# A change to a kernel

A Trainium2 kernel in raw Bass. Each change is traced through the code before it is run; then its result is given, and at the end why.

## The inputs

From the reference program:

~~~python
D_MODEL = 1024
BATCH = 1
SEQ = 512
DEPTH = 2
DA_HEADS = 4
DA_QK_DIM = 64
DA_V_DIM = 2 * DA_QK_DIM
DA_QK_WIDTH = DA_HEADS * 2 * DA_QK_DIM
DA_WIDTH = DA_HEADS * DA_V_DIM
ROPE_THETA = 500000.0
ROT_DIM = DA_QK_DIM // 4
Q_BLOCK = 128
HG_HEADS = 4
HG_K_DIM = 128
HG_V_DIM = 128
HG_K_WIDTH = HG_HEADS * HG_K_DIM
HG_V_WIDTH = HG_HEADS * HG_V_DIM
HG_CHUNK = 64
FFN_HIDDEN = -(-8 * D_MODEL // (3 * 256)) * 256
NORM_EPS = 1e-6
IN_SIZES = (DA_QK_WIDTH, DA_QK_WIDTH, DA_WIDTH,
            HG_K_WIDTH, HG_K_WIDTH, HG_K_WIDTH, HG_V_WIDTH, HG_V_WIDTH,
            D_MODEL, D_MODEL)
IN_WIDTH = sum(IN_SIZES)
DEPTH_2 = 1
N_Q_HEADS = 8
N_KV_HEADS = 2
HEAD_DIM = 64
Q_GROUP = N_Q_HEADS // N_KV_HEADS
ATTN_WIDTH = N_Q_HEADS * HEAD_DIM
KV_WIDTH = N_KV_HEADS * HEAD_DIM
WINDOW = 128
BLOCK = 128
N_BUCKETS = 32
MAX_DISTANCE = 128
NEG_INF = -1e30
SSM_WIDTH = D_MODEL // 2
SSM_GROUP = 16
SSM_GROUPS = SSM_WIDTH // SSM_GROUP
SSM_STATE = 64
DT_MIN = 1e-3
def setup_inputs(seed=0):
    out = dict(first_inputs(seed))
    for name, value in second_inputs(seed + 1).items():
        if name != "x":
            out[name + "_2"] = value
    return out
def setup_inputs(seed=0):
    import zlib
    import numpy as np
    out = dict(_drawn_inputs(seed))
    spreads = {}
    factors = {'da_norm': 3.727,
     'hg_norm': 6.02,
     'ffn_norm': 2.699,
     'sinks_2': 8.0,
     'lam_re_2': 64.0,
     'b_re_2': 3.062,
     'b_im_2': 3.071,
     'c_re_2': 3.086,
     'c_im_2': 3.091}
    for name, (base, spread) in spreads.items():
        noise = np.random.default_rng([zlib.crc32(name.encode()), seed]).standard_normal(out[name].shape)
        drawn = base * np.exp(spread * noise) if base else spread * noise
        out[name] = __import__('jax').numpy.asarray(drawn.astype(out[name].dtype))
    for name, factor in factors.items():
        out[name] = (out[name] * factor).astype(out[name].dtype)
    return out
~~~

## The kernel

This version passes the check below. Parts that the changes do not touch are left out, as marked.

~~~python
import math
from contextlib import ExitStack
import numpy as np
import concourse.bass as bass
from concourse import mybir
F32 = mybir.dt.float32
F32R = mybir.dt.float32r
I32 = mybir.dt.int32
U8 = mybir.dt.uint8
ALU = mybir.AluOpType
ACT = mybir.ActivationFunctionType
AX = mybir.AxisListType
ds = bass.ds
P = 128
D = 1024
S = 512
KD = D // P
TB = S // P
DEPTH = 2
HEADS = 4
BW = HEADS * P
FT = -(-8 * D // (3 * 256)) * 2
EPS = 1e-6
UC = 256
UNIT = KD * UC
C_AQ, C_AK, C_AV, C_BQ, C_BFF, C_BFB, C_BI, C_BG, C_GA, C_GB = (
    0, 512, 1024, 1536, 2048, 2560, 3072, 3584, 4096, 5120)
WIN_RUNS = [(C_BFF, 2), (C_BQ, 1), (C_BI, 1), (C_AQ, 3), (C_GA, 4), (C_BG, 1)]
U_BFF, U_BQ, U_BI, U_ATT, U_GATES, U_BG, U_WA, U_WB, U_WO, U_GU, U_DN, U_LAYER = (
    0, 2, 3, 4, 7, 11, 12, 13, 14, 16, 27, 33)
J_WA, J_WB, J_WO, J_GU, J_DN, J_LAYER = 12, 14, 16, 18, 29, 31
QH, KVH, HD = 8, 2, 64
D_FF = 4 * D
GROUPS, GC, NS = 32, 16, 64
PAIRS = GROUPS // 2
CT = 8
CH = S // CT
NEG = -1e30
U_SECOND = 27
C2_Q, C2_K, C2_V, C2_U, C2_GA, C2_GB = 0, 512, 640, 768, 1280, 2304
TWO_PI = 2 * math.pi
PI_HI = 6.28125
PI_MID = float(np.float32(np.floor((TWO_PI - PI_HI) * 2**21) / 2**21))
PI_LO = float(np.float32(TWO_PI - PI_HI - PI_MID))
GELU = 2 * math.sqrt(2 / math.pi)
ROUND = 1.5 * 2**23
PI_MAX = 3.1415925
R_ATTN, R_FFN, R_DA, R_HG, R_LB, R_FINAL, R_PRE2, R_POST2, R_MPRE2, R_MPOST2, R_ALL = (
    0, 16, 32, 40, 48, 64, 72, 80, 88, 96, 104)
L_ATTN, L_FFN, L_DA, L_HG, L_LB, L_OMLB, L_NLAM, L_ALL = 0, 8, 16, 20, 24, 32, 40, 41
KB = 1024
class Signal:
    def __init__(self, sem, per_layer=0, credit=0):
        self.sem, self.per, self.credit = sem, per_layer, credit
    def at(self, layer, k):
        return layer * self.per + (k + self.credit)
def step(m, s, k):
    return m + (s + k) // 2, (s + k) % 2
def lam_init(layer):
    return 0.8 - 0.6 * math.exp(-0.3 * layer)
def t5_bucket(d, buckets=32, most=128):
    exact = buckets // 2
    if d < exact:
        return d
    f = np.float32(np.log(np.float32(d) / np.float32(exact))) / np.float32(math.log(most / exact))
    return min(exact + int(np.float32(f) * np.float32(buckets - exact)), buckets - 1)
def build_kernel(nc, io):
    with ExitStack() as ctx:
        build_in(nc, io, ctx)
def build_in(nc, io, ctx):
    def sb(name, shape, dt=F32):
        return ctx.enter_context(nc.sbuf_tensor(name, shape, dt))
    def sem(name, per_layer=0, credit=0):
        return Signal(ctx.enter_context(nc.semaphore(name)), per_layer, credit)
    xT = sb("xT", [P, KD, S])
# ... lines 76 to 101 left out
    ARENA = 107 * KB
    base = nc.sbuf_base
    sb("arena", [P, ARENA // 4])
    def at(name, kb, shape, dt=F32):
        n = 4 * int(np.prod(shape[1:])) if dt != U8 else int(np.prod(shape[1:]))
        assert kb * KB + n <= ARENA, name
        return nc.alloc_sbuf_tensor_at(name, shape, dt, offset=base + int(kb * KB))
# ... lines 109 to 156 left out
    g2a = at("g2a", 12, [P, KD, S])
    g2b = at("g2b", 28, [P, KD, S])
    uc = at("uc", 44, [P, GROUPS, 4, GC])
    U = at("U", 60, [P, GROUPS, CH])
    Wt = at("Wt", 68, [P, 2, PAIRS, CT + 1, GC])
    Et = at("Et", 44, [P, 2, PAIRS, CT, GC])
    wt_tmp = at("wt_tmp", 25, [P, PAIRS, CT + 1, GC])
    bias = at("bias", 86.5, [P, QH, 2 * P])
    k_pad = at("k_pad", 86.5, [P, CT, 2 * P])
    him = at("him", 86.5, [P, PAIRS, CH])
    b_re, b_im = at("b_re", 94.5, [P, PAIRS, GC]), at("b_im", 95.5, [P, PAIRS, GC])
    c_tok = at("c_tok", 96.5, [P, 2, 4, 2, NS])
    c_t = at("c_t", 100.5, [P, 2, PAIRS, GC])
    e_tmp = at("e_tmp", 94.5, [P, PAIRS, CT, GC])
    lg = at("lg", 94.5, [P, 4, 2 * P])
    pT = at("pT", 98.5, [P, 2, 4 * P])
    rot = at("rot", 94.5, [P, 2, PAIRS, CH])
    bb = at("bb", 102.5, [P, 2, PAIRS, GC])
    rot_tmp = at("rot_tmp", 102.5, [P, 2, PAIRS, CH // 2])
    hre = at("hre", 102.5, [P, PAIRS, CH])
# ... lines 177 to 187 left out
    s_tmp = at("s_tmp", 44, [P, 3, PAIRS, CH])
    yt = at("yt", 44, [CH, CT, GROUPS * GC])
    z2 = at("z2", 60, [P, 4, S])
    z_w = at("z_w", 44, [P, 2, 4, S])
    Win = nc.alloc_sbuf_tensor_at("Win", [P, 2, PAIRS, P], F32, offset=h_hi_at)
    Toep = nc.alloc_sbuf_tensor_at("Toep", [P, GROUPS, P], F32, offset=h_lo_at)
    z_hi = at("z_hi", 68, [P, 4, S], F32R)
    z_lo = at("z_lo", 76, [P, 4, S], F32R)
# ... lines 196 to 208 left out
    t5_dram = nc.dram_tensor("t5_dram", (QH, 3 * P), F32, kind="Internal").ap()
    psG = ctx.enter_context(nc.psum_tensor("psG", [P, 4, S], F32))
    psH = ctx.enter_context(nc.psum_tensor("psH", [P, 4, S], F32))
    DNORMS = 2
    NT = 2 * KD + HEADS
# ... lines 214 to 223 left out
    x_tr = sem("x_tr")
    x_cp = sem("x_cp")
# ... lines 226 to 230 left out
    x_done = sem("x_done", 2 * KD, credit=KD)
# ... lines 232 to 267 left out
    def w_src(m, s, src, eng):
        eng.wait_ge(lo_done.sem, m * 2 + (s + 1))
        k, c = src.shape[1], src.shape[2]
        dst = raw[:, s, 0:k * c].rearrange("p (k c) -> p k c", k=k)
        for half in (slice(0, 64), slice(64, P)):
            eng.dma_start(dst[half], src[half]).then_inc(raw_in[s].sem, 16)
    def split_hi(act, m, s):
        act.wait_ge(raw_in[s].sem, m * 32 + 32)
        act.wait_ge(tick.sem, m * 4 + (2 * s + 2))
        act.copy(w_hi[:, s, :], raw[:, s, :]).then_inc(hi_done.sem, 1)
    def T(m, s, half):
        return m * 4 + (2 * s + 1 + half + tick.credit)
    def triple(pe, out, a_hi, a_lo, b_hi, b_lo, first, last):
        pe.matmul(out, a_hi, b_hi, start=first, stop=False)
        pe.matmul(out, a_hi, b_lo, start=False, stop=False)
        return pe.matmul(out, a_lo, b_hi, start=False, stop=last)
    def unit_ready(pe, m, s):
        pe.wait_ge(lo_done.sem, m * 2 + (s + 1 + lo_done.credit))
    def bank_ready(pe, jm, b):
        pe.wait_ge(psum_free[b].sem, jm + 1)
    def pe_feature(pe, m, s, jm, b, x_hi, x_lo, k_wait=None, tiles=(0, 1)):
# ... lines 289 to 301 left out
    def pe_token(pe, m, s, jm, b):
        unit_ready(pe, m, s)
        bank_ready(pe, jm, b)
        wh = w_hi[:, s, :].rearrange("p (k c) -> p k c", k=KD)
        wl = w_lo[:, s, :].rearrange("p (k c) -> p k c", k=KD)
        for t in range(TB):
            for k in range(KD):
                c = slice(t * P, (t + 1) * P)
                out = psG[:, 2 * b + t // 2, (t % 2) * UC:(t % 2 + 1) * UC]
                mm = triple(pe, out, h_hi[:, k, c], h_lo[:, k, c], wh[:, k, :], wl[:, k, :], k == 0, k == KD - 1)
            if t % 2:
                mm.then_inc(tick.sem, 1)
# ... lines 314 to 326 left out
    def square_pair(act, layer, i, pair, src):
        two = slice(2 * pair, 2 * pair + 2)
        act.activation(h_tmp[:, two, :], src[:, two, :], ACT.Square).then_inc(d_sq.sem, 1)
    def sum_pair(pe, layer, i, pair):
        pe.wait_ge(d_sq.sem, d_sq.at(layer, 4 * i + pair + 1))
        for k in (2 * pair, 2 * pair + 1):
            mm = pe.matmul(psH[:, 0, :], ones[:, 0:1].broadcast_to([P, P]), h_tmp[:, k, :],
                           start=k == 0, stop=k == KD - 1)
        if pair == 3:
            mm.then_inc(d_ss.sem, 1)
    def rms_act(act, layer, i):
        act.wait_ge(d_ss.sem, d_ss.at(layer, i + 1))
        act.activation(rms[:, :], psH[:, 0, :], ACT.Sqrt, scale=1.0 / D, bias=eps_ap).then_inc(d_sd.sem, 1)
    def inverse_rms(dve, layer, i):
        dve.wait_ge(d_sd.sem, d_sd.at(layer, i + 1))
        dve.reciprocal(rms[:, :], rms[:, :])
        dve.drain()
    def split_act(act, layer, t0, tmp, hi, n):
        for k in range(n):
            act.wait_ge(n_tmp.sem, n_tmp.at(layer, t0 + k + 1))
            act.copy(hi(k), tmp[:, k, :]).then_inc(n_hi.sem, 1)
    def split_dve(dve, layer, t0, src, tmp, gain, scale, hi, lo, n):
        for k in range(n + 1):
            if k < n:
                dve.scalar_tensor_tensor(out=tmp[:, k, :], in0=src[:, k, :], scalar=gain[:, k:k + 1],
                                         in1=scale(k), op0=ALU.mult, op1=ALU.mult).then_inc(n_tmp.sem, 1)
            if k > 0:
                dve.wait_ge(n_hi.sem, n_hi.at(layer, t0 + k))
                dve.tensor_tensor(lo(k - 1), tmp[:, k - 1, :], hi(k - 1).bitcast(F32), ALU.subtract)\
                   .then_inc(n_lo.sem, 1)
    def rms_split_dve(dve, layer, i, t0, gain):
        inverse_rms(dve, layer, i)
        split_dve(dve, layer, t0, xT, h_tmp, gain, lambda k: rms[:, :], h_hi_t, h_lo_t, KD)
    def heads_act(act, layer):
        act.activation(sq_a[:, :, :], oa[:, :, :], ACT.Square)
        act.activation(sq_b[:, :, :], ob[:, :, :], ACT.Square).then_inc(n_sq.sem, 1)
        act.wait_ge(n_ss.sem, n_ss.at(layer, 1))
        act.activation(rms[0:2 * HEADS, :], psH[0:2 * HEADS, 0, :], ACT.Sqrt, scale=1.0 / P,
                       bias=eps_ap[0:2 * HEADS, :]).then_inc(n_sd.sem, 1)
    def heads_sum_pe(pe, layer):
        pe.wait_ge(n_sq.sem, n_sq.at(layer, 1))
        for n in range(2 * HEADS):
            mm = pe.matmul(psH[0:2 * HEADS, 0, :], one_hot[:, 2 * HEADS - n:4 * HEADS - n],
                           (sq_a, sq_b)[n // HEADS][:, n % HEADS, :], start=n == 0, stop=n == 2 * HEADS - 1)
        mm.then_inc(n_ss.sem, 1)
    def heads_inverse(dve, layer):
        dve.wait_ge(n_sd.sem, n_sd.at(layer, 1))
        dve.reciprocal(rms[0:2 * HEADS, :], rms[0:2 * HEADS, :]).then_inc(n_rs.sem, 1)
    def heads_spread_pe(pe, layer, b):
        if b == 0:
            pe.wait_ge(n_rs.sem, n_rs.at(layer, 1))
        else:
            pe.wait_ge(n_tmp.sem, n_tmp.at(layer, T_DA + HEADS))
        for a in range(HEADS):
            n = b * HEADS + a
            mm = pe.matmul(psH[:, a, :], ident[0:2 * HEADS, n:n + 1].broadcast_to([2 * HEADS, P]),
                           rms[0:2 * HEADS, :], start=True, stop=True)
        mm.then_inc(n_rb.sem, 1)
    eps_ap = small[:, 48:49]
    def h_hi_t(k):
        return h_hi[:, k, :]
    def h_lo_t(k):
        return h_lo[:, k, :]
    T_ATTN, T_DA, T_FFN = 0, KD, KD + HEADS
    def halves(x, h):
        return x[:, :, :].rearrange("p a (n two i) -> p (a n) two i", two=2, i=h)
    def totals(level):
        n = HEADS * S >> level
        t = Tx if level % 2 == 0 else Ty
        return t[:, :, 0:n]
    ALL_PAIRS = DEPTH * U_LAYER + U_SECOND
# ... lines 398 to 447 left out
    def blk(x, a, j):
        return x[:, a, j * P:(j + 1) * P]
    def mate_pe(pe, layer):
        pe.wait_ge(lev_up.sem, lev_up.at(layer, 9))
        pe.wait_ge(lev_cp.sem, lev_cp.at(layer, 8))
        for a in range(HEADS):
            for s in range(TB):
                k, q = (Kf, Qf) if s % 2 == 0 else (Kb, Qb)
                mm = pe.matmul(psH[:, a, s * P:(s + 1) * P], blk(k, a, s), blk(q, a, s ^ 1), start=True, stop=True)
        mm.then_inc(lev_mm.sem, 1)
# ... lines 458 to 503 left out
    def qk_pe(pe, layer):
        for n, x in enumerate((a_q, a_k)):
            pe.wait_ge(rope_d.sem, rope_d.at(layer, n + 1))
            for a in range(HEADS):
                i = n * HEADS + a
                if not n and a >= 2:
                    pe.wait_ge(av_cp.sem, av_cp.at(layer, a + 1))
                if n:
                    pe.wait_ge(qk_cp.sem, qk_cp.at(layer, i - 3))
                for t in range(TB):
                    mm = pe.transpose(psH[:, a, t * P:(t + 1) * P], x[:, t, a * P:(a + 1) * P], ident[:, :])
                mm.then_inc(qk_tr.sem, 1)
    def qk_act(act, layer):
        for i in range(2 * HEADS):
            act.wait_ge(qk_tr.sem, qk_tr.at(layer, i + 1))
            if i < HEADS:
                act.activation(qT[:, i, :], psH[:, i, :], ACT.Copy, scale=64 ** -0.5).then_inc(qk_cp.sem, 1)
            else:
                act.copy(kT[:, i - HEADS, :], psH[:, i - HEADS, :]).then_inc(qk_cp.sem, 1)
    STEPS = HEADS * TB
# ... lines 524 to 610 left out
    def reduce_angle(dve, out, ang, k, cosine):
        dve.tensor_scalar(k, ang, 1 / TWO_PI, 0.25 if cosine else 0.0, ALU.mult, ALU.add)
        dve.drain()
        dve.tensor_scalar(k, k, ROUND, ROUND, ALU.add, ALU.subtract)
        dve.drain()
        dve.scalar_tensor_tensor(out=out, in0=k, scalar=-PI_HI, in1=ang, op0=ALU.mult, op1=ALU.add)
        dve.drain()
        dve.scalar_tensor_tensor(out=out, in0=k, scalar=-PI_MID, in1=out, op0=ALU.mult, op1=ALU.add)
        dve.drain()
        dve.scalar_tensor_tensor(out=out, in0=k, scalar=-PI_LO, in1=out, op0=ALU.mult, op1=ALU.add)
        dve.drain()
        if cosine:
            dve.tensor_scalar(out, out, math.pi / 2, None, ALU.add)
            dve.drain()
        return dve.tensor_scalar(out, out, PI_MAX, -PI_MAX, ALU.min, ALU.max)
    def setup_pool(pool):
        pool.sem_inc(lo_done.sem, lo_done.credit)
        pool.memset(ident[:, :], 0.0).then_inc(consts.sem, 1)
        pool.memset(ones[:, :], 1.0).then_inc(consts.sem, 1)
        pool.memset(small[:, 48:49], EPS).then_inc(consts.sem, 1)
        pool.iota(iota_s[:, :], [[0, P]], base=0, channel_multiplier=1).then_inc(consts.sem, 1)
        pool.iota(iota_t[:, :], [[1, P]], base=0, channel_multiplier=0).then_inc(consts.sem, 1)
        pool.wait_ge(consts.sem, 5)
        pool.affine_select(out=ident[:, :], in_=ident[:, :], compare_op=ALU.not_equal, fill=1.0, base=0,
                           pattern=[[-1, P]], channel_multiplier=1).then_inc(consts.sem, 1)
    def setup_sync(sp):
        sp.dma_start(x_tok[:, :, :], io["x"].rearrange("a (t p) d -> p (a t) d", p=P)).then_inc(ld_x.sem, 16)
        rows = [(R_ATTN, io["attn_norm"].rearrange("l (k p) -> (l k) p", p=P)),
                (R_FFN, io["ffn_norm"].rearrange("l (k p) -> (l k) p", p=P)),
                (R_DA, io["da_norm"].rearrange("l (k p) -> (l k) p", p=P)),
                (R_HG, io["hg_norm"].rearrange("l (k p) -> (l k) p", p=P)),
                (R_LB, io["hg_lb_logits"].rearrange("d l (k p) -> (d l k) p", p=P)),
                (R_FINAL, io["final_norm"].rearrange("(k p) -> k p", p=P)),
# ... lines 644 to 647 left out
        for r, src in rows:
            sp.dma_start(par_rows[r:r + src.shape[0], :], src).then_inc(ld_par.sem, 16)
        sp.dma_start(lam_rows[:, :, :].rearrange("p a d -> p (a d)"),
                     io["da_lambda"].rearrange("l a d -> (l a d)").partition_broadcast(P))\
# ... lines 652 to 654 left out
    def setup_pe_part(pe):
        pe.sem_inc(tick.sem, tick.credit)
        pe.wait_ge(consts.sem, 6)
        pe.wait_ge(ld_par.sem, 160)
        pe.transpose(psG[:, 0, 0:R_ALL], par_rows[:, :], ident[0:R_ALL, 0:R_ALL]).then_inc(setup_pe.sem, 1)
        pe.wait_ge(ld_x.sem, 16)
        for k in range(KD):
            if k >= TB:
                pe.wait_ge(x_cp.sem, k - TB + 1)
            for t in range(TB):
                mm = pe.transpose(psH[:, k % TB, t * P:(t + 1) * P], x_tok[:, t, k * P:(k + 1) * P], ident[:, :])
            mm.then_inc(x_tr.sem, 1)
    def setup_dve(dve):
        dve.sem_inc(psum_free[0].sem, 1)
# ... lines 669 to 683 left out
        dve.tensor_copy(pos_f[:, :], pos_i[:, :])
        dve.drain()
        dve.tensor_reduce(small[:, 50:54], lam[:, :, 0, :], AX.X, ALU.add)
        for f in range(8):
            dve.tensor_scalar(ropew[:, 0, :, f], pos_f[:, :], inv_freq[f], None, ALU.mult)
        dve.drain()
        reduce_angle(dve, ropew[:, 1], ropew[:, 0], ropec[:, :, :], True)
        reduce_angle(dve, ropew[:, 2], ropew[:, 0], ropes[:, :, :], False)
        dve.drain().then_inc(setup.sem, 1)
        dve.wait_ge(setup_act.sem, 1)
        dve.tensor_tensor(lbw[:, 3], lbw[:, 1], lbw[:, 2], ALU.add)
        dve.drain()
        dve.reciprocal(lbw[:, 0], lbw[:, 3])
        dve.drain()
        for l in range(DEPTH):
            dve.tensor_tensor(lbw[:, 1 + l], lbw[:, 1 + l], lbw[:, 0], ALU.mult)
        dve.drain()
        dve.tensor_tensor(lbw[:, 3], lbw[:, 1], lbw[:, 2], ALU.add)
        dve.tensor_copy(lbw[:, 4], lbw[:, 1])
# ... lines 703 to 717 left out
            dve.tensor_scalar(lay[:, l, L_OMLB:L_OMLB + 8], lay[:, l, L_LB:L_LB + 8], -1.0, 1.0, ALU.mult, ALU.add)
        dve.wait_ge(consts.sem, 5)
        dve.tensor_tensor(xor[:, :], iota_s[:, :], iota_t[:, :], ALU.bitwise_xor)
        dve.drain()
        for j in range(7):
            dve.tensor_scalar(masks[:, j, :], xor[:, :], float(1 << j), None, ALU.is_ge)
        dve.memset(one_hot[:, :], 0.0)
        dve.drain()
        dve.memset(one_hot[:, 2 * HEADS:2 * HEADS + 1], 1.0)
        for k in range(KD):
            dve.wait_ge(x_tr.sem, k + 1)
            dve.tensor_copy(xT[:, k, :], psH[:, k % TB, :]).then_inc(x_cp.sem, 1)
            if k % 2:
                dve.drain().then_inc(x_done.sem, 2)
    def setup_act_part(act):
        act.wait_ge(setup.sem, 1)
        act.activation(lbw[:, 1:3], lbw[:, 1:3], ACT.Exp)
        act.wait_ge(setup.sem, 2)
        act.activation(small[:, 54:58], small[:, 50:54], ACT.Exp)
        act.activation(ropec[:, :, :], ropew[:, 1], ACT.Sin)
        act.activation(ropes[:, :, :], ropew[:, 2], ACT.Sin)
        act.drain().then_inc(setup_act.sem, 1)
    def layer_sync(sp, l):
        def w(name, rows, cols):
            return io[name][ds(l, 1), rows, cols].rearrange("a (k p) c -> p (a k) c", p=P)
        m = l * U_LAYER
# ... lines 744 to 763 left out
    def layer_pe(pe, l):
        um, jm = l * U_LAYER, l * J_LAYER
        def first_tile(k):
            pe.wait_ge(n_lo.sem, n_lo.at(l, T_ATTN + k + 1))
# ... lines 768 to 794 left out
        def merged_tile(k):
            pe.wait_ge(m_lod.sem, m_lod.at(l, k + 1))
# ... lines 797 to 802 left out
        def ffn_tile(k):
            pe.wait_ge(n_lo.sem, n_lo.at(l, T_FFN + k + 1))
# ... lines 805 to 811 left out
                def hidden_tile(k, v=v):
                    pe.wait_ge(f_lod.sem, f_lod.at(l, KD * v + k + 1))
# ... lines 814 to 817 left out
        sum_pair(pe, l + 1, 0, 3)
    def pe_part(pe, m, s, b, x_hi, x_lo, k0, nk, first, last, k_wait=None):
        unit_ready(pe, m, s)
        wh = w_hi[:, s, 0:nk * UC].rearrange("p (k c) -> p k c", k=nk)
        wl = w_lo[:, s, 0:nk * UC].rearrange("p (k c) -> p k c", k=nk)
        for j in range(2):
            for k in range(nk):
                if k_wait is not None and j == 0:
                    k_wait(k)
                c = slice(j * P, (j + 1) * P)
                mm = triple(pe, psG[:, 2 * b + j, :], wh[:, k, c], wl[:, k, c], x_hi[:, k0 + k, :],
                            x_lo[:, k0 + k, :], first and k == 0, last and k == nk - 1)
            mm.then_inc(tick.sem, 1)
# ... lines 831 to 873 left out
        def output_gate(u):
            m, s = um + U_BG, u
            split_hi(act, m + 1, s)
            for j in range(2):
                act.wait_ge(tick.sem, T(m, s, j))
                mm = act.activation(sg[:, 2 * u + j, :], psG[:, 2 * s + j, :], ACT.Sigmoid)
            mm.then_inc(psum_free[s].sem, 1)
            act.drain().then_inc(g_sig.sem, 1)
# ... lines 882 to 922 left out
    def layer_dve(dve, l):
# ... lines 924 to 964 left out
        for a in range(HEADS):
            dve.wait_ge(g_hi.sem, g_hi.at(l, a + 1))
            dve.tensor_tensor(o_lo[:, HEADS + a, :], ob[:, a, :], o_hi[:, HEADS + a, :].bitcast(F32),
                              ALU.subtract).then_inc(g_lo.sem, 1)
        dve.wait_ge(g_sig.sem, g_sig.at(l, 4))
        for u in range(2):
# ... lines 971 to 990 left out
        with dve.Fori(0, 2) as i:
            for s in range(2):
# ... lines 993 to 996 left out
                mm.then_inc(psum_free[s].sem, 1)
                dve.drain().then_inc(x_done.sem, 2)
        rms_split_dve(dve, l, 1, T_FFN, cur[:, L_FFN:L_FFN + KD])
        with dve.Fori(0, FT // 2) as i:
# ... lines 1001 to 1012 left out
            for j in range(2):
                dve.wait_ge(f_hid.sem, f_hid.at(l, 0) + i * 2 + (j + 1))
                dve.tensor_tensor(hid_lo[:, ds(i * 2 + j, 1), :].rearrange("p a t -> p (a t)"), ht[:, j, :],
                                  hid_hi[:, ds(i * 2 + j, 1), :].bitcast(F32).rearrange("p a t -> p (a t)"),
                                  ALU.subtract).then_inc(f_lod.sem, 1)
        with dve.Fori(0, 2) as i:
            for c in range(2):
# ... lines 1020 to 1024 left out
                mm.then_inc(psum_free[c].sem, 1)
                dve.drain().then_inc(x_done.sem, 2)
    UB, JB = DEPTH * U_LAYER, DEPTH * J_LAYER
    (V_Q, V_KV, V_U, V_G, V_WA, V_GLU, V_WS, V_WO, V_FA, V_DA, V_FB, V_DB) = (
        0, 2, 3, 5, (13, 15), 14, 16, 18, 22, 30, 38, 46)
    (K_WA, K_GLU, K_WS, K_WO, K_FA, K_DA, K_FB, K_DB) = (13, 17), 15, 19, 23, 27, 35, 39, 47
    def un(k):
        return step(UB, 0, k)
    def jn(k):
        return step(JB, 0, k)
    def Tn(k, half):
        return T(*un(k), half)
    def split_next(act, k):
        if k + 2 < 2 * U_SECOND:
            split_hi(act, *un(k + 2))
# ... lines 1040 to 1042 left out
    toep_ld = sem("toep_ld")
    s2_pe, s2_act, s2_dve, s2_pool = sem("s2_pe"), sem("s2_act"), sem("s2_dve"), sem("s2_pool")
    q_ev, u_ev = sem("q_ev"), sem("u_ev")
    l_mm, l_lg, l_nm, l_ex, l_p = sem("l_mm"), sem("l_lg"), sem("l_nm"), sem("l_ex"), sem("l_p")
    l_tr, l_pt, l_av, l_ov = sem("l_tr"), sem("l_pt"), sem("l_av"), sem("l_ov")
    g2_sig = sem("g2_sig")
    u_tr, u_cp, e_ok = sem("u_tr"), sem("u_cp"), sem("e_ok")
    k_mm, k_cp = sem("k_mm"), sem("k_cp")
    win_tr, win_cp = sem("win_tr"), sem("win_cp")
    g_mm, h_ok = sem("g_mm"), sem("h_ok")
    y_mm, y_cp, z_tr, z_cp = sem("y_mm"), sem("y_cp"), sem("z_tr"), sem("z_cp")
    z_sq, z_in, z_sg, z_ok, z_hid, z_lod = (sem("z_sq"), sem("z_in"), sem("z_sg"), sem("z_ok"), sem("z_hid"),
                                            sem("z_lod"))
    glu_sg, zz_ok, zz_hid, zz_lod = sem("glu_sg"), sem("zz_ok"), sem("zz_hid"), sem("zz_lod")
    o2_hid, o2_lod = sem("o2_hid"), sem("o2_lod")
    m2_sum, m2_hid, m2_lod = sem("m2_sum"), sem("m2_hid"), sem("m2_lod")
    y_ok = sem("y_ok")
    x2_ok = sem("x2_ok")
    f2_r, f2_q, f2_hid, f2_lod = sem("f2_r"), sem("f2_q", credit=2), sem("f2_hid"), sem("f2_lod")
    o_tr, o_cp = sem("o_tr"), sem("o_cp")
    def second_sync(sp):
        w2 = io["w_in_2"][0].rearrange("(k p) c -> p k c", p=P)
        for s in range(2):
            w_src(*un(V_Q + s), w2[:, :, C2_Q + UC * s:C2_Q + UC * (s + 1)], sp)
        sp.wait_ge(x_done.sem, x_done.at(DEPTH, 0))
        with nc.allow_non_contiguous_dma(reason="small parameter layouts"):
            sp.dma_start(s_lam[0:16, :], io["lam_re_2"].rearrange("o (q g) p -> (o q) (g p)", g=2)).then_inc(ld2.sem, 16)
# ... lines 1070 to 1075 left out
            for r, name in enumerate(("c_re_2", "c_im_2")):
                src = io[name].rearrange("o (t g) c p -> (o g c) t p", t=4)
                for dup in range(2):
                    sp.dma_start(c_tok[:, r, :, dup, :], src).then_inc(ld2.sem, 16)
            sp.dma_start(t5_rb[:, :], io["rel_bias_2"].rearrange("b h -> h b")).then_inc(ld2.sem, 16)
            sp.dma_start(sink[:, :], io["sinks_2"].rearrange("o h -> (o h)").partition_broadcast(P)).then_inc(ld2.sem, 16)
# ... lines 1082 to 1096 left out
        def w_attn(s):
            m, sl = un(V_WA[s])
            sp.wait_ge(lo_done.sem, m * 2 + sl + 1)
            dst = raw[:, sl, :].rearrange("p (k c) -> p k c", k=4)
            for g in range(KVH):
                sp.dma_start(dst[HD * g:HD * g + HD], wa[g, :, :, 512 * s:512 * s + 512]).then_inc(raw_in[sl].sem, 16)
# ... lines 1103 to 1105 left out
        for i in range(CT):
            for q in range(4):
                sp.dma_start(Toep[GC * i:GC * i + GC, :, :].rearrange("p (t q) c -> p q t c", q=4)[:, q],
                             k_pad[32 * q:32 * q + GC, :, P - GC * i:2 * P - GC * i]).then_inc(toep_ld.sem, 16)
        w_attn(1)
        for s in range(2):
# ... lines 1112 to 1127 left out
        for t in range(TB):
            sp.wait_ge(o_cp.sem, TB + t + 1)
            sp.dma_start(out[:, t, :], x_out[:, t, :]).then_inc(st_out.sem, 16)
        sp.wait_ge(st_out.sem, 16 * TB)
    def second_pool(pool):
        pool.memset(exch[:, :], 0.0).then_inc(consts.sem, 1)
        pool.wait_ge(consts.sem, 7)
        pool.affine_select(out=exch[:, :], in_=exch[:, :], compare_op=ALU.not_equal, fill=1.0, base=-(P - 1),
                           pattern=[[1, P]], channel_multiplier=1).then_inc(consts.sem, 1)
    def tables_dve(dve):
        d, a = dve, s5
        DT, LR, LI, MAG, CO, SI, AR, AI, FR, FI, A, B, C = range(13)
        def tt(o, x, y, op):
            return d.tensor_tensor(o, x, y, op)
# ... lines 1142 to 1246 left out
        tt = dve.tensor_tensor
# ... lines 1248 to 1260 left out
    def square_dve(dve):
        tt, a = dve.tensor_tensor, s5
        MAG, CO, SI, A, B, C = 3, 4, 5, 10, 11, 12
        for _ in range(3):
            tt(a[:, A], a[:, CO], a[:, CO], ALU.mult)
            tt(a[:, B], a[:, SI], a[:, SI], ALU.mult)
            tt(a[:, C], a[:, CO], a[:, SI], ALU.mult)
            tt(a[:, MAG], a[:, MAG], a[:, MAG], ALU.mult)
            dve.drain()
            tt(a[:, CO], a[:, A], a[:, B], ALU.subtract)
            dve.tensor_scalar(a[:, SI], a[:, C], 2.0, None, ALU.mult)
            dve.drain()
    def rot_dve(dve):
        tt, a = dve.tensor_tensor, s5
        MAG, CO, SI = 3, 4, 5
# ... lines 1276 to 1297 left out
    def second_pe(pe):
# ... lines 1299 to 1301 left out
        def first_tile(k):
            pe.wait_ge(n_lo.sem, n_lo.at(DEPTH, k + 1))
# ... lines 1304 to 1412 left out
        for r in range(2):
            for q in range(PAIRS):
                for half in range(2):
                    rows = slice(NS * half, NS * half + NS)
                    mm = pe.matmul(psH[rows, 2 * r + q // 8, (q % 8) * CH:(q % 8 + 1) * CH], Win[:, r, q, rows],
                                   U[:, 2 * q + half, :], start=True, stop=True)
        mm.then_inc(g_mm.sem, 1)
        pe.wait_ge(o2_lod.sem, 4)
        pe_branch2(pe, V_WA[0], K_WA[0], o2_hi, o2_lo)
        pe.wait_ge(toep_ld.sem, 16 * 32)
        pe.wait_ge(h_ok.sem, 1)
        for n in range(2):
            if n:
                pe.wait_ge(y_cp.sem, 4)
            for i in range(16):
                g = 16 * n + i
                q, rows = g // 2, slice(NS * (g % 2), NS * (g % 2) + NS)
                out = psH[0:CH, 2 * (i % 2) + i // 8, i // 2 % 4 * P:(i // 2 % 4 + 1) * P]
                pe.matmul(out, U[:, g, :], Toep[:, g, :], start=True, stop=False)
                pe.matmul(out, hre[rows, q, :], Wt[rows, 0, q, 1:CT + 1, :].rearrange("p n c -> p (n c)"),
                          start=False, stop=False)
                mm = pe.matmul(out, him[rows, q, :], Wt[rows, 1, q, 1:CT + 1, :].rearrange("p n c -> p (n c)"),
                               start=False, stop=True)
                if i % 8 >= 6:
                    mm.then_inc(y_mm.sem, 1)
        pe.wait_ge(y_cp.sem, 8)
        for f in range(4):
            for j in range(CT):
                mm = pe.transpose(psH[:, f, j * CH:(j + 1) * CH], yt[:, j, f * P:(f + 1) * P], ident[0:CH, 0:CH])
            mm.then_inc(z_tr.sem, 1)
        pe.wait_ge(z_lod.sem, 4)
        pe_branch2(pe, V_GLU, K_GLU, z_hi, z_lo)
        pe_branch2(pe, V_WA[1], K_WA[1], o2_hi, o2_lo)
        pe.wait_ge(zz_lod.sem, 4)
        for k in range(2):
            pe_branch2(pe, V_WS + k, K_WS + 2 * k, zz_hi, zz_lo)
        def merged_tile(k):
            pe.wait_ge(m2_lod.sem, k + 1)
        for k in range(4):
            pe_feature(pe, *un(V_WO + k), *jn(K_WO + k), m2_hi, m2_lo, merged_tile if k == 0 else None)
            if k:
# ... lines 1454 to 1457 left out
        def mlp_tile(k):
            pe.wait_ge(n_lo.sem, n_lo.at(DEPTH, KD + k + 1))
# ... lines 1460 to 1469 left out
                    m, s = un(vd + 2 * c + v)
                    def hidden_tile(k, v=v, half=half):
                        pe.wait_ge(f2_lod.sem, HT2 * half + KD * v + k + 1)
                    pe_part(pe, m, s, b, hid2_hi, hid2_lo, KD * v, KD, v == 0, v == 1,
                            hidden_tile if c == 0 else None)
                    if half and c and v == 0:
                        sum_pair(pe, DEPTH, 4, c - 1)
        sum_pair(pe, DEPTH, 4, 3)
        for h in range(2):
            for t in range(TB):
                n = TB * h + t
                if t == 0:
                    pe.wait_ge(x2_ok.sem, 2 * KD + 4 * h + 4)
                if n >= 4:
                    pe.wait_ge(o_cp.sem, n - 3)
                for k in range(4):
                    mm = pe.transpose(psH[:, n % 4, k * P:(k + 1) * P], xT[:, 4 * h + k, t * P:(t + 1) * P],
                                      ident[:, :])
                mm.then_inc(o_tr.sem, 1)
    def pe_branch2(pe, k, j, x_hi, x_lo):
        m, s = un(k)
        unit_ready(pe, m, s)
        wh = w_hi[:, s, :].rearrange("p (k c) -> p k c", k=4)
        wl = w_lo[:, s, :].rearrange("p (k c) -> p k c", k=4)
        nt = 4
        for t in range(nt):
            jm, b = jn(j + t // 2)
            if t % 2 == 0:
                bank_ready(pe, jm, b)
            for kk in range(4):
                c = slice(t * P, (t + 1) * P)
                mm = triple(pe, psG[:, 2 * b + t % 2, :], wh[:, kk, c], wl[:, kk, c], x_hi[:, kk, :], x_lo[:, kk, :],
                            kk == 0, kk == 3)
            if t % 2:
                mm.then_inc(tick.sem, 1)
    def bank2(j, t):
        return 2 * jn(j + t // 2)[1] + t % 2
    def attention_out(act, n):
        act.wait_ge(l_av.sem, n + 1)
        rows = slice(HD * (n % 2), HD * (n % 2) + HD)
        act.copy(q2[rows, :, (n // 2) * P:(n // 2 + 1) * P],
                 psH[rows, 2, :].rearrange("p (j q) -> p j q", j=4)).then_inc(l_ov.sem, 1)
    def second_act(act):
        rms_act(act, DEPTH, 0)
        for p in range(4):
            act.wait_ge(x2_ok.sem, 2 * p + 2)
            square_pair(act, DEPTH, 1, p, xT)
        rms_act(act, DEPTH, 1)
# ... lines 1518 to 1531 left out
        act.wait_ge(tick.sem, Tn(V_KV, 1))
        act.copy(v2[:, :, :].rearrange("p t c -> p (t c)"), psG[:, 2 * b + 1, :]).then_inc(psum_free[b].sem, 1)
        act.drain().then_inc(q_ev.sem, 1)
        act.wait_ge(s2_dve.sem, 2)
# ... lines 1536 to 1562 left out
        for n in range(8):
# ... lines 1564 to 1567 left out
            def gate_tile(j):
                act.wait_ge(tick.sem, Tn(V_G + n, j))
                t = 2 * n + j
                return act.activation((g2a, g2b)[t // KD][:, t % KD, :], psG[:, 2 * b + j, :], ACT.Sigmoid)
# ... lines 1572 to 1577 left out
            w = 2 if n // 2 else 1
            act.copy(pT[:, 0:w, :], psH[:, 2:2 + w, :]).then_inc(l_pt.sem, 1)
        attention_out(act, 7)
        act.drain().then_inc(g2_sig.sem, 1)
        for n in range(4):
# ... lines 1583 to 1585 left out
            act.copy(Win[:, r, q:q + 8, :].rearrange("p q c -> p (q c)"),
                     psH[:, b:b + 2, :].rearrange("p a b -> p (a b)")).then_inc(win_cp.sem, 1)
        act.wait_ge(g_mm.sem, 1)
        for f in range(4):
            act.copy(o2_hi[:, f, :], q2[:, f, :]).then_inc(o2_hid.sem, 1)
        split_next(act, V_WA[0])
        for n in range(8):
            act.wait_ge(y_mm.sem, n + 1)
            act.copy(yt[:, :, n // 2 * P:(n // 2 + 1) * P].rearrange("c j (g two o) -> c two g j o", g=4, two=2)[:, n % 2],
                     psH[0:CH, 2 * (n % 2) + n // 2 % 2, :].rearrange("c (g j o) -> c g j o", g=4, j=CT))\
               .then_inc(y_cp.sem, 1)
        for f in range(4):
            act.wait_ge(z_tr.sem, f + 1)
            src = psH[:, f, :].rearrange("p (j c) -> p c j", j=CT)
            act.copy(z2[:, f, :].rearrange("p (c j) -> p c j", j=CT), src)
        act.drain()
        for f in range(4):
            act.activation(z_w[:, 0, f, :], z2[:, f, :], ACT.Square).then_inc(z_sq.sem, 1)
        for f in range(4):
            act.wait_ge(z_in.sem, f + 1)
            act.activation(z_w[:, 1, f, :], z_w[:, 0, f, :], ACT.Sigmoid, scale=GELU).then_inc(z_sg.sem, 1)
        for f in range(4):
            act.wait_ge(z_ok.sem, f + 1)
            act.copy(z_hi[:, f, :], z2[:, f, :]).then_inc(z_hid.sem, 1)
        split_next(act, V_GLU)
        for t in range(4):
            act.wait_ge(tick.sem, Tn(V_GLU, t // 2))
            mm = act.activation(z_w[:, 0, t, :], psG[:, bank2(K_GLU, t), :], ACT.Sigmoid)
            if t % 2:
                mm.then_inc(psum_free[jn(K_GLU + t // 2)[1]].sem, 1)
                act.drain().then_inc(glu_sg.sem, 1)
        for f in range(4):
            act.wait_ge(zz_ok.sem, f + 1)
            act.copy(zz_hi[:, f, :], z2[:, f, :]).then_inc(zz_hid.sem, 1)
        split_next(act, V_WA[1])
        for k in range(2):
            split_next(act, V_WS + k)
            for t in range(4 * k, 4 * k + 4):
                act.wait_ge(m2_sum.sem, t + 1)
                act.copy(m2_hi[:, t, :], g2a[:, t, :]).then_inc(m2_hid.sem, 1)
        for k in range(4):
            if k:
# ... lines 1628 to 1633 left out
        for p in range(4):
            act.wait_ge(x2_ok.sem, KD + 2 * p + 2)
            square_pair(act, DEPTH, 3, p, xT)
        rms_act(act, DEPTH, 3)
# ... lines 1638 to 1663 left out
    def lg_w(n):
        return lg[:, :, 0:(2 * P if n // 2 else P)]
    def second_dve(dve):
        inverse_rms(dve, DEPTH, 0)
        for k in range(KD):
            dve.scalar_tensor_tensor(out=xT[:, k, :], in0=xT[:, k, :], scalar=par[:, R_FINAL + k:R_FINAL + k + 1],
                                     in1=rms[:, :], op0=ALU.mult, op1=ALU.mult).then_inc(x2_ok.sem, 1)
        rms_split_dve(dve, DEPTH, 1, 0, par[:, R_PRE2:R_PRE2 + KD])
        tables_dve(dve)
# ... lines 1673 to 1712 left out
            rows = slice(32 * q, 32 * q + GC)
            dve.tensor_tensor(k_pad[rows, :, P:P + GC], k_pad[rows, :, P:P + GC], s_eye[rows, :, :], ALU.add)
        dve.drain().then_inc(k_cp.sem, 1)
        rot_dve(dve)
        tt = dve.tensor_tensor
        for f in range(4):
            dve.wait_ge(o2_hid.sem, f + 1)
            tt(o2_lo[:, f, :], q2[:, f, :], o2_hi[:, f, :].bitcast(F32), ALU.subtract).then_inc(o2_lod.sem, 1)
        dve.wait_ge(g_mm.sem, 1)
        dve.wait_ge(toep_ld.sem, 16 * 32)
        gr = psH[:, 0:2, :].rearrange("p a (q c) -> p (a q) c", c=CH)[:, :, 0:CH - 1]
        gi = psH[:, 2:4, :].rearrange("p a (q c) -> p (a q) c", c=CH)[:, :, 0:CH - 1]
        rc, rs = rot[:, 0, :, 1:CH], rot[:, 1, :, 1:CH]
        dve.memset(hre[:, :, 0:1], 0.0)
        dve.memset(him[:, :, 0:1], 0.0)
        tt(hre[:, :, 1:CH], rc, gr, ALU.mult)
        tt(him[:, :, 1:CH], rc, gi, ALU.mult)
        tt(s_tmp[:, 0, :, 1:CH], rs, gi, ALU.mult)
        tt(s_tmp[:, 1, :, 1:CH], rs, gr, ALU.mult)
        dve.drain()
        tt(hre[:, :, 1:CH], hre[:, :, 1:CH], s_tmp[:, 0, :, 1:CH], ALU.add)
        tt(him[:, :, 1:CH], him[:, :, 1:CH], s_tmp[:, 1, :, 1:CH], ALU.subtract)
        dve.drain()
        flat = "p q c -> p (q c)"
        for r, x in enumerate((hre, him)):
            dve.tensor_tensor_scan(s_tmp[:, r].rearrange(flat), d0[:, :, :].rearrange(flat),
                                   x[:, :, :].rearrange(flat), 0.0, ALU.mult, ALU.add)
        dve.drain()
# ... lines 1741 to 1746 left out
        dve.drain()
        tt(him[:, :, :], him[:, :, :], s_tmp[:, 1], ALU.add).then_inc(h_ok.sem, 1)
        def gated(gate, u, k, v):
            for j in range(4):
                t = 4 * u + j
                dve.wait_ge(tick.sem, Tn(v, j // 2))
                mm = tt(gate[:, t, :], gate[:, t, :], psG[:, bank2(k, j), :], ALU.mult)
                if j % 2:
                    mm.then_inc(psum_free[jn(k + j // 2)[1]].sem, 1)
        dve.wait_ge(g2_sig.sem, 1)
        gated(g2a, 0, K_WA[0], V_WA[0])
        for f in range(4):
            dve.wait_ge(z_sq.sem, f + 1)
            dve.tensor_scalar(z_w[:, 0, f, :], z_w[:, 0, f, :], 0.044715, 1.0, ALU.mult, ALU.add)
            dve.drain()
            tt(z_w[:, 0, f, :], z_w[:, 0, f, :], z2[:, f, :], ALU.mult).then_inc(z_in.sem, 1)
        for f in range(4):
            dve.wait_ge(z_sg.sem, f + 1)
            tt(z2[:, f, :], z2[:, f, :], z_w[:, 1, f, :], ALU.mult).then_inc(z_ok.sem, 1)
        for f in range(4):
            dve.wait_ge(z_hid.sem, f + 1)
            tt(z_lo[:, f, :], z2[:, f, :], z_hi[:, f, :].bitcast(F32), ALU.subtract).then_inc(z_lod.sem, 1)
        for f in range(4):
            dve.wait_ge(glu_sg.sem, f // 2 + 1)
            tt(z2[:, f, :], z2[:, f, :], z_w[:, 0, f, :], ALU.mult).then_inc(zz_ok.sem, 1)
        for f in range(4):
            dve.wait_ge(zz_hid.sem, f + 1)
            tt(zz_lo[:, f, :], z2[:, f, :], zz_hi[:, f, :].bitcast(F32), ALU.subtract).then_inc(zz_lod.sem, 1)
        gated(g2a, 1, K_WA[1], V_WA[1])
        for u in range(2):
            gated(g2b, u, K_WS + 2 * u, V_WS + u)
# ... lines 1778 to 1780 left out
            for t in range(4 * u, 4 * u + 4):
                dve.wait_ge(m2_hid.sem, t + 1)
                tt(m2_lo[:, t, :], g2a[:, t, :], m2_hi[:, t, :].bitcast(F32), ALU.subtract).then_inc(m2_lod.sem, 1)
        for k in range(4):
            b = jn(K_WO + k)[1]
# ... lines 1786 to 1792 left out
        for half, vf, kf, vd, kd in ((0, V_FA, K_FA, V_DA, K_DA), (1, V_FB, K_FB, V_DB, K_DB)):
            with dve.Fori(0, 4) as i:
                for s in range(2):
# ... lines 1796 to 1800 left out
                    for j in range(2):
                        t = 2 * s + j
                        dve.wait_ge(f2_hid.sem, i * 4 + (16 * half + t + 1))
                        tt(hid2_lo[:, ds(i * 4 + t, 1), :].rearrange("p a t -> p (a t)"), hq2[:, j, :],
                           hid2_hi[:, ds(i * 4 + t, 1), :].bitcast(F32).rearrange("p a t -> p (a t)"),
                           ALU.subtract).then_inc(f2_lod.sem, 1)
            for c in range(4):
                b = jn(kd + c)[1]
# ... lines 1809 to 1819 left out
        for n in range(8):
            dve.wait_ge(o_tr.sem, n + 1)
            dve.tensor_copy(x_out[:, n % TB, (n // TB) * S:(n // TB + 1) * S], psH[:, n % 4, :]).then_inc(o_cp.sem, 1)
    def post_dve(dve, i, r):
        inverse_rms(dve, DEPTH, i)
        for k in range(KD + 1):
            if k < KD:
                dve.scalar_tensor_tensor(out=y2[:, k, :], in0=y2[:, k, :], scalar=par[:, r + k:r + k + 1],
                                         in1=rms[:, :], op0=ALU.mult, op1=ALU.mult)
            dve.drain()
            if k:
                dve.tensor_tensor(xT[:, k - 1, :], xT[:, k - 1, :], y2[:, k - 1, :], ALU.add).then_inc(x2_ok.sem, 1)
    @block.sync
    def _(sp):
        setup_sync(sp)
        with sp.Fori(0, DEPTH) as l:
            layer_sync(sp, l)
        second_sync(sp)
    @block.gpsimd
    def _(pool):
        setup_pool(pool)
        second_pool(pool)
        with pool.Fori(0, ALL_PAIRS) as m:
            for s in range(2):
                pool.wait_ge(hi_done.sem, m * 2 + (s + 1))
                pool.tensor_tensor(w_lo[:, s, :], raw[:, s, :], w_hi[:, s, :].bitcast(F32), ALU.subtract)\
                    .then_inc(lo_done.sem, 1)
    @block.scalar
    def _(act):
        setup_act_part(act)
        split_hi(act, 0, 0)
        split_hi(act, 0, 1)
        for p in range(4):
            act.wait_ge(x_done.sem, 2 * p + 2)
            square_pair(act, 0, 0, p, xT)
        with act.Fori(0, DEPTH) as l:
            layer_act(act, l)
        second_act(act)
    @block.vector
    def _(dve):
        setup_dve(dve)
        with dve.Fori(0, DEPTH) as l:
            layer_dve(dve, l)
        second_dve(dve)
    @block.tensor
    def _(pe):
        setup_pe_part(pe)
        pe.wait_ge(x_cp.sem, TB + 1)
        for p in range(4):
            sum_pair(pe, 0, 0, p)
        with pe.Fori(0, DEPTH) as l:
            layer_pe(pe, l)
        second_pe(pe)
_INS = ["x", "positions", "w_in", "da_lambda", "da_norm", "hg_lb_logits", "hg_norm", "w_a", "w_b", "w_o", "attn_norm",
# ... lines 1874 to 1877 left out
def kernel(**inputs):
# ... lines 1879 to 1884 left out
    for name in _INS:
        a = _np.ascontiguousarray(inputs[name])
        arrays[f"in_{name}_dram"] = a
        io[name] = nc.dram_tensor(f"in_{name}_dram", a.shape, _mybir.dt.from_np(a.dtype), kind="ExternalInput").ap()
    io["out"] = nc.dram_tensor("out_0_dram", (1, S, D), F32, kind="ExternalOutput").ap()
# ... lines 1890 to 1893 left out
~~~

## The check

Each version is built for the chip and then run in the instruction-level simulator with its race detector on. The run must end, and the outputs must be finite and agree with the reference within bounds. A version can fail by a data race, a semaphore race, a deadlock, NaN or inf, wrong values, a read of memory that it has not written, or a refusal by the build. The simulator fills memory that was never written with NaN and refuses most reads of bytes that still belong to an earlier tile.

## Change 1, to the kernel above

~~~diff
--- before.py
+++ after.py
@@ -163,7 +163,7 @@
     wt_tmp = at("wt_tmp", 25, [P, PAIRS, CT + 1, GC])
     bias = at("bias", 86.5, [P, QH, 2 * P])
     k_pad = at("k_pad", 86.5, [P, CT, 2 * P])
-    him = at("him", 86.5, [P, PAIRS, CH])
+    him = at("him", 0, [P, PAIRS, CH])
     b_re, b_im = at("b_re", 94.5, [P, PAIRS, GC]), at("b_im", 95.5, [P, PAIRS, GC])
     c_tok = at("c_tok", 96.5, [P, 2, 4, 2, NS])
     c_t = at("c_t", 100.5, [P, 2, PAIRS, GC])
@@ -690,6 +690,11 @@
         reduce_angle(dve, ropew[:, 1], ropew[:, 0], ropec[:, :, :], True)
         reduce_angle(dve, ropew[:, 2], ropew[:, 0], ropes[:, :, :], False)
         dve.drain().then_inc(setup.sem, 1)
+        for k in range(KD):
+            dve.wait_ge(x_tr.sem, k + 1)
+            dve.tensor_copy(xT[:, k, :], psH[:, k % TB, :]).then_inc(x_cp.sem, 1)
+            if k % 2:
+                dve.drain().then_inc(x_done.sem, 2)
         dve.wait_ge(setup_act.sem, 1)
         dve.tensor_tensor(lbw[:, 3], lbw[:, 1], lbw[:, 2], ALU.add)
         dve.drain()
@@ -724,11 +729,6 @@
         dve.memset(one_hot[:, :], 0.0)
         dve.drain()
         dve.memset(one_hot[:, 2 * HEADS:2 * HEADS + 1], 1.0)
-        for k in range(KD):
-            dve.wait_ge(x_tr.sem, k + 1)
-            dve.tensor_copy(xT[:, k, :], psH[:, k % TB, :]).then_inc(x_cp.sem, 1)
-            if k % 2:
-                dve.drain().then_inc(x_done.sem, 2)
     def setup_act_part(act):
         act.wait_ge(setup.sem, 1)
         act.activation(lbw[:, 1:3], lbw[:, 1:3], ACT.Exp)
@@ -1049,7 +1049,7 @@
     u_tr, u_cp, e_ok = sem("u_tr"), sem("u_cp"), sem("e_ok")
     k_mm, k_cp = sem("k_mm"), sem("k_cp")
     win_tr, win_cp = sem("win_tr"), sem("win_cp")
-    g_mm, h_ok = sem("g_mm"), sem("h_ok")
+    g_mm, g_rd, h_ok = sem("g_mm"), sem("g_rd"), sem("h_ok")
     y_mm, y_cp, z_tr, z_cp = sem("y_mm"), sem("y_cp"), sem("z_tr"), sem("z_cp")
     z_sq, z_in, z_sg, z_ok, z_hid, z_lod = (sem("z_sq"), sem("z_in"), sem("z_sg"), sem("z_ok"), sem("z_hid"),
                                             sem("z_lod"))
@@ -1420,19 +1420,23 @@
         pe.wait_ge(o2_lod.sem, 4)
         pe_branch2(pe, V_WA[0], K_WA[0], o2_hi, o2_lo)
         pe.wait_ge(toep_ld.sem, 16 * 32)
-        pe.wait_ge(h_ok.sem, 1)
+        pe.wait_ge(g_rd.sem, 1)
         for n in range(2):
             if n:
                 pe.wait_ge(y_cp.sem, 4)
+            def y_bank(i):
+                return psH[0:CH, 2 * (i % 2) + i // 8, i // 2 % 4 * P:(i // 2 % 4 + 1) * P]
+            for i in range(16):
+                pe.matmul(y_bank(i), U[:, 16 * n + i, :], Toep[:, 16 * n + i, :], start=i % 8 < 2, stop=False)
+            if n == 0:
+                pe.wait_ge(h_ok.sem, 1)
             for i in range(16):
                 g = 16 * n + i
                 q, rows = g // 2, slice(NS * (g % 2), NS * (g % 2) + NS)
-                out = psH[0:CH, 2 * (i % 2) + i // 8, i // 2 % 4 * P:(i // 2 % 4 + 1) * P]
-                pe.matmul(out, U[:, g, :], Toep[:, g, :], start=True, stop=False)
-                pe.matmul(out, hre[rows, q, :], Wt[rows, 0, q, 1:CT + 1, :].rearrange("p n c -> p (n c)"),
+                pe.matmul(y_bank(i), hre[rows, q, :], Wt[rows, 0, q, 1:CT + 1, :].rearrange("p n c -> p (n c)"),
                           start=False, stop=False)
-                mm = pe.matmul(out, him[rows, q, :], Wt[rows, 1, q, 1:CT + 1, :].rearrange("p n c -> p (n c)"),
-                               start=False, stop=True)
+                mm = pe.matmul(y_bank(i), him[rows, q, :], Wt[rows, 1, q, 1:CT + 1, :].rearrange("p n c -> p (n c)"),
+                               start=False, stop=i % 8 >= 6)
                 if i % 8 >= 6:
                     mm.then_inc(y_mm.sem, 1)
         pe.wait_ge(y_cp.sem, 8)
@@ -1440,8 +1444,9 @@
             for j in range(CT):
                 mm = pe.transpose(psH[:, f, j * CH:(j + 1) * CH], yt[:, j, f * P:(f + 1) * P], ident[0:CH, 0:CH])
             mm.then_inc(z_tr.sem, 1)
-        pe.wait_ge(z_lod.sem, 4)
-        pe_branch2(pe, V_GLU, K_GLU, z_hi, z_lo)
+        def gelu_tile(k):
+            pe.wait_ge(z_lod.sem, k + 1)
+        pe_branch2(pe, V_GLU, K_GLU, z_hi, z_lo, gelu_tile)
         pe_branch2(pe, V_WA[1], K_WA[1], o2_hi, o2_lo)
         pe.wait_ge(zz_lod.sem, 4)
         for k in range(2):
@@ -1476,17 +1481,16 @@
                         sum_pair(pe, DEPTH, 4, c - 1)
         sum_pair(pe, DEPTH, 4, 3)
         for h in range(2):
-            for t in range(TB):
-                n = TB * h + t
-                if t == 0:
-                    pe.wait_ge(x2_ok.sem, 2 * KD + 4 * h + 4)
-                if n >= 4:
-                    pe.wait_ge(o_cp.sem, n - 3)
-                for k in range(4):
-                    mm = pe.transpose(psH[:, n % 4, k * P:(k + 1) * P], xT[:, 4 * h + k, t * P:(t + 1) * P],
+            for k in range(4):
+                pe.wait_ge(x2_ok.sem, 2 * KD + 4 * h + k + 1)
+                for t in range(TB):
+                    if h and k == 0:
+                        pe.wait_ge(o_cp.sem, t + 1)
+                    mm = pe.transpose(psH[:, t, k * P:(k + 1) * P], xT[:, 4 * h + k, t * P:(t + 1) * P],
                                       ident[:, :])
-                mm.then_inc(o_tr.sem, 1)
-    def pe_branch2(pe, k, j, x_hi, x_lo):
+                    if k == 3:
+                        mm.then_inc(o_tr.sem, 1)
+    def pe_branch2(pe, k, j, x_hi, x_lo, k_wait=None):
         m, s = un(k)
         unit_ready(pe, m, s)
         wh = w_hi[:, s, :].rearrange("p (k c) -> p k c", k=4)
@@ -1497,6 +1501,8 @@
             if t % 2 == 0:
                 bank_ready(pe, jm, b)
             for kk in range(4):
+                if k_wait is not None and t == 0:
+                    k_wait(kk)
                 c = slice(t * P, (t + 1) * P)
                 mm = triple(pe, psG[:, 2 * b + t % 2, :], wh[:, kk, c], wl[:, kk, c], x_hi[:, kk, :], x_lo[:, kk, :],
                             kk == 0, kk == 3)
@@ -1598,15 +1604,14 @@
             act.wait_ge(z_tr.sem, f + 1)
             src = psH[:, f, :].rearrange("p (j c) -> p c j", j=CT)
             act.copy(z2[:, f, :].rearrange("p (c j) -> p c j", j=CT), src)
-        act.drain()
-        for f in range(4):
-            act.activation(z_w[:, 0, f, :], z2[:, f, :], ACT.Square).then_inc(z_sq.sem, 1)
-        for f in range(4):
-            act.wait_ge(z_in.sem, f + 1)
-            act.activation(z_w[:, 1, f, :], z_w[:, 0, f, :], ACT.Sigmoid, scale=GELU).then_inc(z_sg.sem, 1)
-        for f in range(4):
-            act.wait_ge(z_ok.sem, f + 1)
-            act.copy(z_hi[:, f, :], z2[:, f, :]).then_inc(z_hid.sem, 1)
+            act.activation(z_w[:, 0, f, :].rearrange("p (c j) -> p c j", j=CT), src, ACT.Square).then_inc(z_sq.sem, 1)
+        for f in range(5):
+            if f < 4:
+                act.wait_ge(z_in.sem, f + 1)
+                act.activation(z_w[:, 1, f, :], z_w[:, 0, f, :], ACT.Sigmoid, scale=GELU).then_inc(z_sg.sem, 1)
+            if f:
+                act.wait_ge(z_ok.sem, f)
+                act.copy(z_hi[:, f - 1, :], z2[:, f - 1, :]).then_inc(z_hid.sem, 1)
         split_next(act, V_GLU)
         for t in range(4):
             act.wait_ge(tick.sem, Tn(V_GLU, t // 2))
@@ -1719,7 +1724,7 @@
             dve.wait_ge(o2_hid.sem, f + 1)
             tt(o2_lo[:, f, :], q2[:, f, :], o2_hi[:, f, :].bitcast(F32), ALU.subtract).then_inc(o2_lod.sem, 1)
         dve.wait_ge(g_mm.sem, 1)
-        dve.wait_ge(toep_ld.sem, 16 * 32)
+        dve.drain()
         gr = psH[:, 0:2, :].rearrange("p a (q c) -> p (a q) c", c=CH)[:, :, 0:CH - 1]
         gi = psH[:, 2:4, :].rearrange("p a (q c) -> p (a q) c", c=CH)[:, :, 0:CH - 1]
         rc, rs = rot[:, 0, :, 1:CH], rot[:, 1, :, 1:CH]
@@ -1728,7 +1733,7 @@
         tt(hre[:, :, 1:CH], rc, gr, ALU.mult)
         tt(him[:, :, 1:CH], rc, gi, ALU.mult)
         tt(s_tmp[:, 0, :, 1:CH], rs, gi, ALU.mult)
-        tt(s_tmp[:, 1, :, 1:CH], rs, gr, ALU.mult)
+        tt(s_tmp[:, 1, :, 1:CH], rs, gr, ALU.mult).then_inc(g_rd.sem, 1)
         dve.drain()
         tt(hre[:, :, 1:CH], hre[:, :, 1:CH], s_tmp[:, 0, :, 1:CH], ALU.add)
         tt(him[:, :, 1:CH], him[:, :, 1:CH], s_tmp[:, 1, :, 1:CH], ALU.subtract)
@@ -1760,12 +1765,14 @@
             dve.tensor_scalar(z_w[:, 0, f, :], z_w[:, 0, f, :], 0.044715, 1.0, ALU.mult, ALU.add)
             dve.drain()
             tt(z_w[:, 0, f, :], z_w[:, 0, f, :], z2[:, f, :], ALU.mult).then_inc(z_in.sem, 1)
-        for f in range(4):
-            dve.wait_ge(z_sg.sem, f + 1)
-            tt(z2[:, f, :], z2[:, f, :], z_w[:, 1, f, :], ALU.mult).then_inc(z_ok.sem, 1)
-        for f in range(4):
-            dve.wait_ge(z_hid.sem, f + 1)
-            tt(z_lo[:, f, :], z2[:, f, :], z_hi[:, f, :].bitcast(F32), ALU.subtract).then_inc(z_lod.sem, 1)
+        for f in range(5):
+            if f < 4:
+                dve.wait_ge(z_sg.sem, f + 1)
+                tt(z2[:, f, :], z2[:, f, :], z_w[:, 1, f, :], ALU.mult).then_inc(z_ok.sem, 1)
+            if f:
+                dve.wait_ge(z_hid.sem, f)
+                tt(z_lo[:, f - 1, :], z2[:, f - 1, :], z_hi[:, f - 1, :].bitcast(F32), ALU.subtract)\
+                    .then_inc(z_lod.sem, 1)
         for f in range(4):
             dve.wait_ge(glu_sg.sem, f // 2 + 1)
             tt(z2[:, f, :], z2[:, f, :], z_w[:, 0, f, :], ALU.mult).then_inc(zz_ok.sem, 1)
~~~

### Trace

1. Hunks, in order.
   - `him` moves from arena offset 86.5 KB to 0.
   - In `setup_dve` the `xT` copy loop (`x_tr`, `x_cp`, `x_done`) moves ahead of `dve.wait_ge(setup_act.sem, 1)`.
   - A new semaphore `g_rd`.
   - `second_pe`: all sixteen Toeplitz matmuls of a half go first, with `start=i % 8 < 2`. They are gated by `g_rd`, and `h_ok` is waited for later.
   - The GLU `pe_branch2` gets a `k_wait` on `z_lod`.
   - The final transposes run k outside t.
   - `second_act`: the drain before the squares is gone. Each Square reads PSUM and writes `z_w[:, 0, f, :]` inside the `z_tr` loop. Sigmoid and split are interleaved.
   - `second_dve`: `toep_ld` wait replaced by a drain, `g_rd` increment added, `z2`/`z_lo` loops interleaved.

2. `him` placement. Size is 16*64*4 = 4096 bytes, so it takes 0 to 4 KB. The old place lay inside `k_pad` (86.5 to 94.5 KB), which the Toeplitz DMAs read, and that explains the old `toep_ld` wait. No printed write on DVE between there and `h_ok` touches `k_pad` any more: `hre` is 102.5 to 106.5, `s_tmp` 44 to 56, `him` 0 to 4. PE keeps its own `toep_ld` wait before reading `Toep`. The tenant of 0 to 4 KB is declared in left-out lines. If it is `q2`, its last printed readers are the `o2_hi` copies (DVE has waited for `o2_hid` 4) and DVE's own `o2_lo` subtracts, which the added `dve.drain()` closes. Nothing printed contradicts the placement, but it stays partly unseen.

3. Setup loop. Can the moved loop starve? PE's `x_tr` 1 to 4 need only `consts`, `ld_par` and `ld_x`; 5 to 8 need `x_cp` 1 to 4, which the loop supplies. No wait on ACT is inside, so no cycle. `sum_pair` writes bank 0 after `x_cp` 5, when k=0 and k=4 have both been copied out. ACT may now square into `h_tmp` while DVE still works on `lbw`, `xor` and `masks`. Whether any of those share bytes with `h_tmp` is in left-out lines and is not judged.

4. Toeplitz grouping. Banks are `2 * (i % 2) + i // 8`: i=0,2,4,6 use bank 0; i=1,3,5,7 bank 2; 8,10,.. bank 1; 9,11,.. bank 3. `start` is true for i=0, 1, 8, 9, exactly the first in each bank. The Trainium skill's PSUM page says a first matmul clears the bits of the whole bank on the quadrants written, and later ones without it overwrite where bits are clear. Outputs have 64 partitions, two whole quadrants, and disjoint 128-column slices. i=2 finds clear bits and overwrites; the `hre` and `him` matmuls then add. In n=1 the starts come after `y_cp` 4, when ACT has emptied all four banks. `y_mm` comes at i=6, 7, 14, 15, banks 0, 2, 1, 3; ACT's n=0..3 read 0, 2, 1, 3. Correct.

5. `g_rd`. DVE's four multiplies read `gr` and `gi` from banks 0 to 3, and the last carries the increment on an in-order queue. The printed later operations read `s_tmp`, not `psH`; lines 1741 to 1746 are left out. PE's overwrite of those banks is ordered behind the reads.

6. GELU on ACT. The new code is `act.wait_ge(z_tr.sem, f + 1)`, copy to `z2`, then Square into `z_w[:, 0, f, :]`. Does anything still live in those bytes? `yt = at("yt", 44, [CH, CT, GROUPS * GC])` and `z_w = at("z_w", 44, [P, 2, 4, S])` start at the same offset. `yt` is 8*512*4 = 16 KB on partitions 0 to 63, from 44 to 60 KB, each j taking 2 KB. `z_w[:, 0, 0, :]` is 44 to 46 KB on all partitions, thus the whole of `yt[:, 0, :]`.
   PE, for f=0, reads columns 0 to 127 of each j, then raises `z_tr` to 1 and goes straight to f=1, whose first transpose reads `yt[:, 0, 128:256]`, bytes 44.5 to 45 KB. There is no wait in that PE loop after `y_cp` 8.
   ACT, released by `z_tr` 1, copies to `z2` (60 KB) and then writes all of 44 to 46 KB. PE's f=1, 2, 3 reads of j=0 have no order against that write.

7. Is it closed elsewhere? Before the change, the f=3 copy needed `z_tr` 4, meaning every transpose of `yt` was complete, before any Square. Now Square f=0 needs only 1. At f=1 the Square writes 46 to 48 KB, j=1, after `z_tr` 2, while PE's f=2 and f=3 still read j=1. At f=2 it is j=2 against f=3. At f=3 `z_tr` is 4 and nothing remains. `yt` and `z_w` are not moved by the diff, and neither `z_in` nor any PE semaphore adds an order. DVE's first `z_w` write likewise follows `z_sq` 1 only, onto the same 44 to 46 KB. The suspicion stands: an unordered write after read across ACT and PE.

8. Square source. The PSUM view `src` with 64 by 8 elements and the SBUF output view have equal shapes, both fp32, legal for ACT. `z2` is written earlier on ACT's in-order queue than the Square that raises `z_sq`; DVE's read of `z2` is behind it.

9. Interleaved loops. ACT: sigmoid 0 needs `z_in` 1; sigmoid 1 needs `z_in` 2; split 0 needs `z_ok` 1. DVE: `z_sg` 1 gives `z_ok` 1; then `z_sg` 2; then `z_hid` 1. At f=4 ACT needs `z_ok` 4, given at DVE's f=3. No cycle. `gelu_tile` waits for `z_lod` 1 to 4 at t=0, covering each `z_hi`/`z_lo` tile; later t reuse them.

10. Final transposes. `x2_ok` reaches 24, and the last wait is 16+4+3+1 = 24. For h=1, k=0 each bank t waits for `o_cp` t+1, so the bank has been copied. `o_tr` rises at k=3 in order of t, matching DVE's `n % 4`. Good.

11. Weighing. Deadlock, accumulation bits and counts close. The hidden tenants in steps 2 and 3 remain unseen. The certain fault is step 6: `z_w` overlaps `yt`, and Square f=0 is ordered only after the first quarter of PE's reads. A race detector should report this even if the timing were kind; values might also go wrong, but the race is expected first.

Verdict before the run: it fails with a data race (chance of passing: 4 in 100).

### Result

The version failed with a data race.

~~~text
RaceCondition: Single-core race (core 0)
WRITE(z_w_132) without proper synchronization with prior op READ(yt_130) which is PE instruction #9350, but this WRITE is only synchronized with PE instructions through #9349.
Prior Instruction I-9871 :  PE Matmult out=[dt.float32@psH_set+512:[[2048, 128], [1, 64]]] in=[dt.float32@ident_set:[[128, 64], [1, 64]], dt.float32@yt_130_set+128:[[4096, 64], [1, 128]]] start_tensor_calc=True stop_tensor_calc=True is_transpose=True tile_size=(64, 128) tile_position=(0, 0) 
Current Instruction I-2331 : ACT Activation out=[dt.float32@z_w_132_set:[[4096, 128], [1, 512]]] in=[dt.float32@psH_set:[[2048, 128], [1, 64], [64, 8]], 0, 1, 0] func=ActivationFunctionType.Square  update:S[z_sq]++1
~~~

## Trying a fix

Steps 6 and 7 found this: the ACT Square writing `z_w_132` meets PE read #9350 of `yt_130` at column 128, the f=1 transpose, with only #9349 ordered. The repair tried here puts `z_tr` 4 before the first Square, since `z_w` covers all of `yt`.

~~~diff
--- before.py
+++ after.py
@@ -1605,4 +1605,6 @@
             src = psH[:, f, :].rearrange("p (j c) -> p c j", j=CT)
             act.copy(z2[:, f, :].rearrange("p (c j) -> p c j", j=CT), src)
+        for f in range(4):
+            src = psH[:, f, :].rearrange("p (j c) -> p c j", j=CT)
             act.activation(z_w[:, 0, f, :].rearrange("p (c j) -> p c j", j=CT), src, ACT.Square).then_inc(z_sq.sem, 1)
         for f in range(5):
~~~

The copy loop ends behind `z_tr` 4, so every PE read of `yt` precedes each `z_w` write, DVE's included. The Squares still read PSUM, so no drain is needed between them and the copies. `z_sq` still reaches 4, and PE's next printed work waits for `z_lod` and writes `psG`. The remaining risk is a hidden fault: `him` at 0 may share bytes with a tensor of the left-out lines that is read later. Chance of passing: 85 in 100.

The patched version passed the check.

The pass confirms that `z_tr` 4 before the first Square closes the race; the patched version was not run on a chip. It cures the fault without surplus order, since the f=3 transposes still read every j of `yt`. It gives up the overlap of the Squares with the transposes. Squares written outside 44 to 60 KB would keep it, untried. The risk named for `him` at 0 rested on left-out lines; no failure came from it.

## Why change 1 failed

A write into aliased bytes must be ordered after every read of their earlier contents, not only after the tile whose source it consumes. That `z_w` and `yt` share bytes comes from the two arena offsets in the code. Before the change, the separate copy loop ended behind `z_tr` 4 and so protected `yt`; the removed `act.drain()` did not.

On a chip nothing orders the pair either, since the Trainium skill has the engines synchronise only through semaphores. A late PE would read squares as `yt` and spoil later `z2` columns. How often that happens is not run.

The trace in hindsight. The trace forecast a data race, and the run gave one. Steps 6 and 7 decided it: the first found the shared bytes, the second ruled out a closing wait elsewhere. Both hold.

Step 2 rested on left-out lines for the tenant of 0 to 4 KB ("If it is `q2`"), step 3 on the unseen placement of `lbw`, `xor`, `masks` and `h_tmp`, and step 5 on unseen later lines. The patched version keeps all three changes, and the check found no race or wrong value there. The same pass covers the Toeplitz grouping and the reordered final transposes; it settles nothing about the chip.

To carry over. When a producer's write is moved into a per-tile loop, compare the offset and size of its output with every buffer the other engine is still reading. A per-tile semaphore frees the source bank, not an aliased buffer whose rows later tiles still read.
